# A change to a kernel

A Trainium2 kernel in raw Bass. Each change is traced through the code before it is run; then its result is given, and at the end why.

## The inputs

From the reference program:

~~~python
D_MODEL = 1024
BATCH = 1
SEQ = 1024
DEPTH = 1
D_MIX = D_MODEL
D_RWKV = D_MIX // 2
D_CONV = D_MIX - D_RWKV
HEAD_DIM = 64
N_RWKV_HEADS = D_RWKV // HEAD_DIM
N_CONV_GROUPS = D_CONV // HEAD_DIM
W_LORA = 32
A_LORA = 32
V_LORA = 32
G_LORA = 96
CONV_WIDTH = 31
FFN_CONV_WIDTH = 3
D_FF = 2816
GLU_COLS = 2 * D_CONV
RWKV_COLS = 3 * D_RWKV + W_LORA + A_LORA + G_LORA
COLS_FIRST = GLU_COLS + RWKV_COLS
COLS_REST = COLS_FIRST + V_LORA
RMS_EPS = 1e-6
LN_EPS = 1e-5
GN_EPS = 64e-5
CHUNK = 64
N_META = 16
PAD = CHUNK - N_META
A_KDIM = 128
A_HEADS = D_MODEL // A_KDIM
A_FDIM = A_HEADS * A_KDIM
A_WIDTH = D_MODEL // 2
A_VDIM = A_WIDTH // A_HEADS
POOL_WINDOWS = (2, 4, 8, 16)
B_GROUPS = 4
B_WIDTH = D_MODEL // 2
B_GDIM = B_WIDTH // B_GROUPS
N_BRANCH = 2
SPLITS = (A_FDIM, 2 * A_FDIM, 2 * A_FDIM + A_WIDTH, 2 * A_FDIM + 2 * A_WIDTH,
          2 * A_FDIM + 2 * A_WIDTH + B_WIDTH, 2 * A_FDIM + 2 * A_WIDTH + B_WIDTH + D_MODEL)
CONV_W = 3
EPS = 1e-6
def setup_inputs(seed=0):
    out = dict(first_inputs(seed))
    for name, value in second_inputs(seed + 1).items():
        if name != "x":
            out[name + "_2"] = value
    return out
def setup_inputs(seed=0):
    import zlib
    import numpy as np
    out = dict(_drawn_inputs(seed))
    spreads = {}
    factors = {'decay_up': 3.453,
     'lnx_b': 8.0,
     'cconv_b': 4.359,
     'cln_b': 8.0,
     'ffn_conv_b': 6.46,
     'meta_tokens_2': 4.113,
     'lb_logits_2': 3.359,
     'norm1_g_2': 2.817,
     'b_f_2': 8.0,
     'head_norm_g_2': 5.998,
     'conv_b_2': 64.0,
     'pool_scale_2': 2.812,
     'norm2_g_2': 8.0}
    for name, (base, spread) in spreads.items():
        noise = np.random.default_rng([zlib.crc32(name.encode()), seed]).standard_normal(out[name].shape)
        drawn = base * np.exp(spread * noise) if base else spread * noise
        out[name] = __import__('jax').numpy.asarray(drawn.astype(out[name].dtype))
    for name, factor in factors.items():
        out[name] = (out[name] * factor).astype(out[name].dtype)
    return out
~~~

## The kernel

This version passes the check below. Parts that the changes do not touch are left out, as marked.

~~~python
import itertools
from collections import namedtuple
from contextlib import ExitStack
import concourse.bass as bass
from concourse import mybir
import numpy as np
ALU = mybir.AluOpType
ACT = mybir.ActivationFunctionType
AX = mybir.AxisListType
F32 = mybir.dt.float32
F32R = mybir.dt.float32r
P = 128
T = 1024
# ... lines 14 to 22 left out
THIRDS = [(0, THIRD), (THIRD, THIRD), (2 * THIRD, T2 - 2 * THIRD)]
BY_TILES = [(0, META + 3 * P), (META + 3 * P, 3 * P), (META + 6 * P, 2 * P)]
H = 8
# ... lines 26 to 31 stand in the diff
CONVW = 31
RMS_EPS = 1e-6
PARAMS = [("mu_first", 12), ("decay_w0", 4), ("iclr_a0", 4), ("k_k", 4), ("k_a", 4), ("r_k", 4),
# ... lines 35 to 40 left out
    pieces, first, row = [], {}, 0
    for name, rows in PARAMS:
        first[name] = row
# ... lines 44 to 51 left out
ROW_TILES = -(-ROWS // P)
def shape_constants():
    p, out = np.arange(P), {}
    out["ident"] = np.eye(P)
    out["head_ones"] = (p[:, None] // N == p[None, :] // N).astype(float)
    out["head_sel"] = (p[:, None] // N == np.arange(2)[None, :]).astype(float)
    s, t = (p % C1)[:, None], np.arange(C1)[None, :]
    out["eye"] = (s == t).astype(float)
    out["before"] = (s < t).astype(float)
# ... lines 61 to 66 stand in the diff
    j, f = np.arange(8)[None, :, None], np.arange(P)[None, None, :]
    out["expand"] = ((p[:, None, None] % N // 2 == j) & (f // N == p[:, None, None] % 2)).reshape(P, T).astype(float)
    windows = np.array([2, 4, 8, 16])[:, None]
    rate = windows / np.minimum(np.arange(1, 17)[None, :], windows)
    out["pool_rate"] = np.broadcast_to(rate.reshape(1, 64), (P, 64))
    at, first = 0, {}
    for name, a in out.items():
        first[name] = (at, a.shape[1])
        at += a.shape[1]
    return np.ascontiguousarray(np.concatenate(list(out.values()), axis=1).astype(np.float32)), first
# ... lines 77 to 79 left out
        self.sem, self.names, self.before, self.turn, self.next = sem, list(names), list(names), len(names), 0
    def order(self, names):
        self.before, self.names = self.names, list(names)
# ... lines 83 to 101 left out
MIXED = 196064
# ... lines 103 to 105 left out
CONV_IN = 27168
V_ROWS = 212960
HIDDEN1 = 44032
WEIGHTS1 = 109568
KEPT1 = 138336
# ... lines 111 to 115 left out
        self.nc, self.tag, self.side, self.at, self.ctx = nc, tag, side, at, ExitStack()
# ... lines 117 to 120 left out
    def sb(self, name, shape, dt=F32):
        if self.at is None:
            return self.ctx.enter_context(self.nc.sbuf_tensor(f"{self.tag}_{name}", shape, dt, side=self.side))
        first = -(-self.at // 128) * 128 if dt == F32R else -(-self.at // 32) * 32
        self.at = first + 4 * int(np.prod(shape[1:]))
        return self.nc.alloc_sbuf_tensor_at(f"{self.tag}_{name}", shape, dt, offset=first)
    def ps(self, name, shape, dt=F32):
        return self.ctx.enter_context(self.nc.psum_tensor(f"{self.tag}_{name}", shape, dt))
    def sem(self, name):
        handle = self.nc.alloc_semaphore(f"{self.tag}_{name}")
        self.used.append(handle)
        return handle
# ... lines 133 to 174 left out
    at, n = CONST_AT[name]
    return consts[:, at:at + n]
def first_norm(nc, ins, consts, table, ident, turned, x_src, gain, hi, lo, col_mu, col_landed, following):
    with Scope(nc, "norm1", at=TOKENS1) as s:
# ... lines 179 to 182 left out
        rows = s.sb("rows", [P, ROW_TILES, P])
# ... lines 184 to 306 left out
        self.psum_free = projected.psum_free
# ... lines 308 to 310 left out
    def load(self, sp, n, slot, src, first=False):
# ... lines 312 to 334 left out
def first_projections(nc, ins, table, col_mu, col_landed, hi, lo, c, rkv, low, conv, projected, quarter0):
# ... lines 336 to 341 left out
    with Scope(nc, "proj1", at=WEIGHTS1) as s:
# ... lines 343 to 353 left out
        def source(n):
            if n < GLU:
                return cols(n // 2 * P + (0 if n % 2 else DR))
            kind, j, m = order[n - GLU]
            return cols(U + j * P) if kind == "rkv" else cols(U + 3 * DR + 64 * j, m)
        def rows(n):
# ... lines 360 to 467 left out
def first_taps(nc, dve, table, c, conv, projected):
    todo = iter([(f, t) for f in range(4) for t in range(min(f, 1), CONVW)])
    def taps(n):
        for f, t in itertools.islice(todo, n):
# ... lines 472 to 476 left out
            else:
# ... lines 478 to 480 left out
                nc.vector.scalar_tensor_tensor(conv[:, f, :], c[:, f, t:t + T], table[:, column:column + 1],
                                               conv[:, f, :], ALU.mult, ALU.add).then_inc(projected.tapped, 1)
# ... lines 483 to 498 left out
LEVELS = 6
QTOK = 4 * C1
QUARTERS = T // QTOK
BLOCKS = PAIRS * QTOK // C1
# ... lines 503 to 505 left out
def quarter_pieces():
    order = [(n, 0) for n in ADMIT] + [("lba0", 0), ("lba1", 0)]
    for i in range(QUARTERS):
# ... lines 509 to 512 left out
        scores = [(n, i) for n in ("lk0", "vt0", "lk1", "vt1", "lk2", "bt0", "lk3", "bt1")]
# ... lines 514 to 523 left out
def early_wout_buffers(nc, w, hi, lo, rkv, conv):
    def at(offset, name, dt=F32R):
        return Scope(nc, "wout1", at=offset).sb(name, [P, D], dt)
    raw = [at(offset, f"raw{e}", F32) for e, offset in enumerate(WOUT1_SLOTS[2 * EARLY:])]
    places = [(WOUT1_SLOTS[2 * n], WOUT1_SLOTS[2 * n + 1]) for n in range(EARLY)]
    places += [(WOUT1_LATE[2 * n], WOUT1_LATE[2 * n + 1]) for n in range(KD - EARLY)]
    w_hi, w_lo = ([at(place[part], f"{name}{k}") for k, place in zip(WOUT1_ORDER, places)]
                  for part, name in enumerate(("w_hi", "w_lo")))
# ... lines 532 to 546 stand in the diff
        a, kf, cumt = (kept.sb(n, rows) for n in ("a", "kf", "cumt"))
        p = kept.sb("p", [P, BLOCKS, C1 + 1])
        assert kept.at >= WOUT1_SLOTS[-1] + D * 4
        masks["head_window"] = kept.sb("head_window", [P, CONST_AT["head_window"][1]])
        keep, gn_eps, ln_eps = (kept.sb(n, [P, w]) for n, w in (("keep", 4), ("gn_eps", 1), ("ln_eps", 1)))
        gate_up = kept.sb("gate_up", [P, DR])
        pend = kept.sb("pend", [P, 2, BLOCKS])
        ones, pick = kept.sb("ones", [P, P]), kept.sb("pick", [P, 30])
# ... lines 555 to 561 stand in the diff
        sg, sqd = (late.sb(n, rows) for n in ("sg", "sqd"))
        y = sg
        ar = [at(CONV_IN).sb("ar0", [P, BLOCKS, 2, C1]), late.sb("ar1", [P, BLOCKS, 2, C1])]
        rkf = [at(CONV_IN + (2 + n) * padded).sb(f"rkf{n}", rows) for n in range(2)]
        bt, xtf, lbr, vt = (late.sb(n, inner) for n in ("bt", "xtf", "lbr", "vt"))
        expand, kt = late.sb("expand", [P, T]), late.sb("kt", inner)
        walked = {"bt": (bt, 10), "xtf": (xtf, 4), "lbr": (lbr, 6), "vt": (vt, 8), "kt": (kt, None)}
        lk = late.sb("lk", [P, BLOCKS, 2, C1])
        conv_square_rows = at(late.at).sb("conv_square", [P, T])
        gs, us, grown = (late.sb(n, [P, PAIRS, N]) for n in ("gs", "us", "grown"))
        st = late.sb("st", [P, 2, PAIRS, N])
        y_std, y_inv = (late.sb(n, [C1 + 16, P]) for n in ("y_std", "y_inv"))
        center = late.sb("center", [P, P])
        assert late.at <= slots[0]
# ... lines 576 to 582 stand in the diff
        gu = s.ps("gu", [P, 2, 256])
        sn = s.ps("sn", [P, 512])
# ... lines 585 to 587 left out
        squared, kat_ready, p_ready, pinv_ready, tt_ready, gs_ready, yc_ready, sqd_ready, gb_ready = (
            s.sem(n) for n in ("squared", "kat_ready", "p_ready", "pinv_ready", "tt_ready", "gs_ready", "yc_ready",
                                "sqd_ready", "gb_ready"))
        floored, inv_ready, y_inv_ready = (s.sem(n) for n in ("floored", "inv_ready", "y_inv_ready"))
        t_ready, x_ready, g_ready, u_ready, s_ready, yu_ready = (
# ... lines 593 to 598 stand in the diff
        lm_ready, rkf_ready = s.sem("lm_ready"), s.sem("rkf_ready")
        ones_ready, conv_summed, mean_ready, centred, conv_squared, conv_var, conv_std, conv_inv, conv_spread = (
# ... lines 601 to 603 left out
        wout_landed = [s.sem(f"wout_landed{e}") for e in range(RAWS)]
        wout_hi_ready, wout_lo_ready, src_hi_ready, src_lo_ready = (
# ... lines 606 to 611 stand in the diff
                return tile[:, 8 * b:8 * b + 8, :]
            return rkv[:, row + b, 0:8 * C1].rearrange("p (m n) -> p m n", n=C1)
        def chunk(name, q, hd, m):
            return eight(name, q, m // 8)[hd, m % 8, :]
        def sigmoid_of(q):
            return sg if q else sg0
        def square_of(q):
            return kk if q else sq0
        def spread_of(q):
            return expand if q else expand0
        def level_mask(l, q):
            return lm[l % 2] if q or l else lm00
# ... lines 624 to 627 left out
        def pair_cols(pair):
            return slice(pair * QTOK, (pair + 1) * QTOK)
        def half(h):
            return slice(512 * h, 512 * h + 512)
        def blocks(b):
            return slice(8 * b, 8 * b + 8)
        def rows_of(n, q, h=None):
            return rkv[:, 4 * n:4 * n + 4, toks(q)] if h is None else rkv[:, 4 * n + 2 * h:4 * n + 2 * h + 2, toks(q)]
        def by_pair(t):
# ... lines 637 to 642 stand in the diff
            return e_free[place[name, q][0]]
        def await_piece(eng, name, q):
            b, n = place[name, q]
            eng.wait_ge(e_ready[b], n)
        def await_taken(eng, name, q):
            b, n = place[name, q]
            eng.wait_ge(e_free[b], n)
        def load(sp):
            sp.wait_ge(projected.psum_free, 2)
# ... lines 652 to 660 left out
        def sync(sp):
            sp.wait_ge(projected.product_ready, 22)
            sp.dma_start(run_mask[:], const_of(consts, "chunk_run")).then_inc(run_landed, 16)
            sp.wait_ge(projected.psum_free, 22)
# ... lines 665 to 675 left out
        def gpsimd_pieces(pool):
            def mask_level(l, q):
                for b in range(2):
                    if l >= 2:
                        if l == 2:
                            pool.wait_ge(xt_ready, 10 * q + b + 1)
# ... lines 682 to 695 stand in the diff
                    await_taken(pool, "bon1", q - 2)
                    await_taken(pool, "bon0", q - 2)
                nc.gpsimd.tensor_tensor(by_pair(rkf[q % 2][:]), rows_of(0, q), by_pair(kf[:]), ALU.mult).then_inc(
                    rkf_ready, 1)
            def conv_sum(f):
                pool.wait_ge(projected.tapped, taps_through(f))
                if f > 1:
# ... lines 703 to 711 stand in the diff
                receptance_key(0)
            if n == 21:
# ... lines 714 to 729 stand in the diff
                pool.wait_ge(wout_hi_ready, n + 1)
                pool.wait_ge(st_ready, 4 * (QUARTERS - 1) + n + 1)
                nc.gpsimd.tensor_tensor(wout.w_lo[n][:], wout.raw[n % RAWS][:], wout.w_hi[n][:], ALU.subtract).then_inc(
                    wout_lo_ready, 1)
        def scalar_pieces(act):
            activation = nc.scalar.activation
            def squares(q):
                if q:
                    await_piece(act, "sum", q - 1)
# ... lines 739 to 743 left out
            def key_std(q):
                act.wait_ge(made, 4)
                await_piece(act, "sum", q)
# ... lines 747 to 750 left out
                last.then_inc(taken("sum", q), 1)
            def sigmoids(q, hs=(0, 1)):
                if q:
                    act.wait_ge(b1_ready, q)
                if q >= 3:
                    await_taken(act, "yx1", q - 3)
                    await_taken(act, "yx0", q - 3)
                for h in hs:
                    for name, dst, bias in (("decay", sigmoid_of(q), "decay_w0"), ("iclr", a, "iclr_a0")):
                        await_piece(act, f"{name}{h}", q)
# ... lines 761 to 764 left out
                        last.then_inc(taken(f"{name}{h}", q), 1)
            def key_scale(q):
# ... lines 767 to 769 left out
                for h in range(2):
                    await_taken(act, f"iclr{h}", q)
                for pair in range(PAIRS):
# ... lines 773 to 775 left out
            def decays(q):
                act.wait_ge(scanned, q + 1)
                if q:
                    act.wait_ge(ar_ready, 3 * q)
# ... lines 780 to 794 stand in the diff
            def turns_out(q, turned):
                act.wait_ge(yu_ready, 4 * q)
                for name in turned:
                    for b in range(2):
                        await_piece(act, f"{name}{b}", q)
                        activation(eight(name, q, b), by_chunk(bank(f"{name}{b}", q)), ACT.Copy).then_inc(
                            taken(f"{name}{b}", q), 1)
            def variances(q, scan_next):
# ... lines 803 to 805 left out
                if q:
                    await_taken(act, "gate1", q - 1)
                    await_taken(act, "gate0", q - 1)
                for h in range(2):
                    activation(sqd[:, half(h)], yp[:, h, :], ACT.Square).then_inc(sqd_ready, 1)
                    activation(y[:, half(h)], yp[:, h, :], ACT.Copy).then_inc(yc_ready, 1)
            def result_std(q):
                await_piece(act, "var", q)
# ... lines 814 to 818 left out
                last.then_inc(taken("var", q), 1)
            def gains(q):
                for h in range(2):
                    await_taken(act, f"yx{h}", q)
# ... lines 823 to 869 left out
        def scalar(act):
# ... lines 871 to 921 left out
                if more:
                    scores_out(i + 1)
# ... lines 924 to 929 stand in the diff
            variances(QUARTERS - 1, False)
            result_std(QUARTERS - 1)
            gains(QUARTERS - 1)
        def vector_pieces(dve):
            vec = nc.vector
            def key_inverse(q):
                await_taken(dve, "sum", q)
                vec.tensor_scalar(std[:], std[:], 1e-12, None, ALU.max).then_inc(floored, 1)
                dve.wait_ge(floored, q + 1)
                if q:
                    await_piece(dve, "kkx1", q - 1)
                    await_piece(dve, "kkx0", q - 1)
                vec.reciprocal(inv[:], std[:]).then_inc(inv_ready, 1)
            def key_norm(q):
                for h in range(2):
                    await_piece(dve, f"kkx{h}", q)
# ... lines 946 to 949 left out
                    last.then_inc(taken(f"kkx{h}", q), 1)
            def await_key_norm(q):
                for h in range(2):
                    await_taken(dve, f"kkx{h}", q)
            def scan(q):
                for h in range(2):
                    await_taken(dve, f"decay{h}", q)
# ... lines 957 to 973 left out
            def decayed_receptance(q):
                r = rows_of(0, q).rearrange("p a (c n) -> p a c n", n=C1)
                vec.tensor_tensor(ar[q % 2][:, :, 1, :].rearrange("p (a c) n -> p a c n", a=PAIRS), r,
                                  p[:, :, 1:C1 + 1].rearrange("p (a c) n -> p a c n", a=PAIRS), ALU.mult).then_inc(
# ... lines 978 to 980 left out
                vec.tensor_copy(pend[:, q % 2, :].unsqueeze(2), p[:, :, C1:C1 + 1]).then_inc(ar_ready, 1)
# ... lines 982 to 984 left out
            def removal_key(q):
                dve.wait_ge(ar_ready, 3 * q + 1)
                vec.tensor_tensor(kk[:], kk[:], a[:], ALU.mult).then_inc(b1_ready, 1)
            def undecayed_removal(q):
# ... lines 989 to 992 left out
                vec.tensor_tensor(rows_of(0, q), by_pair(kk[:]), by_pair(cumt[:]), ALU.mult).then_inc(bk_ready, 1)
            def undecayed_key(q):
                dve.wait_ge(pinv_ready, q + 1)
                dve.wait_ge(kf_ready, q + 1)
# ... lines 997 to 1018 stand in the diff
                if n:
                    dve.wait_ge(yu_ready, n)
                vec.tensor_copy(us[:], gu[:, 1, :].rearrange("p (a n) -> p a n", n=N)).then_inc(us_ready, 1)
            def chain_s(c, q):
                n = 4 * q + c
                dve.wait_ge(s_ready, n + 1)
                new = sn[:, 0:PAIRS * N].rearrange("p (a n) -> p a n", n=N)
                decay = pend[:, q % 2, :].rearrange("p (a c) -> p a c", a=PAIRS)[:, :, c:c + 1].broadcast_to((P, PAIRS, N))
# ... lines 1027 to 1034 left out
            def receptance_scores(b, q):
                await_piece(dve, f"lbr{b}", q)
                dve.wait_ge(yu_ready, 4 * q)
                mask = both[:, 1, :].unsqueeze(1).broadcast_to((P, 8, C1))
                vec.tensor_tensor(eight("lbr", q, b), by_chunk(bank(f"lbr{b}", q)), mask, ALU.mult).then_inc(
                    taken(f"lbr{b}", q), 1)
            def key_scores(n, q):
                await_piece(dve, f"lk{n}", q)
                mask = both[:].unsqueeze(1).broadcast_to((P, 4, 2, C1))
                vec.tensor_tensor(lk[:, 4 * n:4 * n + 4], bank(f"lk{n}", q).rearrange("p (m x n) -> p m x n", x=2, n=C1),
                                  mask, ALU.mult).then_inc(taken(f"lk{n}", q), 1)
            def result_inverse(q):
                await_taken(dve, "var", q)
                if q:
                    await_piece(dve, "yx1", q - 1)
                    await_piece(dve, "yx0", q - 1)
                vec.reciprocal(y_inv[:], y_std[:]).then_inc(y_inv_ready, 1)
            def normed(h, q):
                await_piece(dve, f"yx{h}", q)
                dve.wait_ge(yc_ready, 2 * q + h + 1)
                vec.tensor_tensor(sqd[:, half(h)], bank(f"yx{h}", q), y[:, half(h)], ALU.mult).then_inc(
                    taken(f"yx{h}", q), 1)
            def bonus(h, q):
                await_piece(dve, f"bon{h}", q)
                vec.tensor_tensor(rows_of(2, q, h), by_pair(bank(f"bon{h}", q)), rows_of(2, q, h), ALU.mult).then_inc(
                    taken(f"bon{h}", q), 1)
            def with_bonus(h, q):
                dve.wait_ge(gb_ready, 2 * q + h + 1)
                await_taken(dve, f"bon{h}", q)
                vec.tensor_tensor(by_pair(sqd[:, half(h)]), by_pair(sqd[:, half(h)]), rows_of(2, q, h), ALU.add).then_inc(
                    sum_ready, 1)
            def gated(h, q):
                await_piece(dve, f"gate{h}", q)
# ... lines 1068 to 1139 left out
                vec.scalar_tensor_tensor(center[:], masks["head_ones"][:], -1.0 / N, ident[:], ALU.mult, ALU.add).then_inc(
                    made, 1)
# ... lines 1142 to 1166 left out
                    last = vec.tensor_scalar(rk_ones[:, pair, :], masks["head_ones"][:], col("r_k", pair), None, ALU.mult)
# ... lines 1168 to 1237 left out
        def tensor_pieces(pe):
            mm = nc.tensor.matmul
            def start_piece(name, q):
                b, n = place[name, q]
                if n > 1:
                    pe.wait_ge(e_free[b], n - 1)
                return e[:, b, :]
            def end_piece(last, name, q):
                last.then_inc(e_ready[place[name, q][0]], 1)
            def low_rank(name, h, q):
                rows, n, up = {"decay": (slice(0, 32), 0, ups), "iclr": (slice(32, 64), 0, ups),
# ... lines 1249 to 1272 left out
            def bonus(h, q):
# ... lines 1274 to 1279 left out
                end_piece(last, f"bon{h}", q)
            def source(n, m, q):
                return rkv[:, 4 * n + m // 4, toks(q, m % 4)]
            def scores(name, ms, n, q, x):
                width = C1 * (x.stop - x.start)
                out = start_piece(name, q)
                for i, m in enumerate(ms):
                    for hd in heads:
# ... lines 1288 to 1293 stand in the diff
                    pe.wait_ge(made, 5)
                turned = center if name == "vt" else ident
                for i in range(8):
                    for hd in heads:
                        last = mm(out[hd, i * C1:(i + 1) * C1], source(n, 8 * b + i, q)[hd], turned[hd, hd],
# ... lines 1299 to 1322 stand in the diff
            def out_gu(which, hd, pair):
                return gu[hd, which, pair * N:(pair + 1) * N]
            def chain_g_keys(c, q):
                n = 4 * q + c
                if c == 0:
                    for k in range(4):
                        await_taken(pe, f"lk{k}", q)
                    for b in range(2):
                        await_taken(pe, f"vt{b}", q)
                if n:
                    pe.wait_ge(us_ready, n)
                for pair, m, hd in each(c):
                    last = mm(out_gu(0, hd, pair), lk[hd, m, 0, :], chunk("vt", q, hd, m), start=pair == 0, stop=n == 0,
                              skip_group_check=True)
                if n == 0:
                    last.then_inc(g_ready, 1)
            def chain_g_state(c, q):
# ... lines 1340 to 1343 left out
                for pair, m, hd in each(c):
                    last = mm(out_gu(0, hd, pair), ar[q % 2][hd, m, 0, :], st[hd, n % 2, pair, :], start=False, stop=True,
                              skip_group_check=True)
                last.then_inc(g_ready, 1)
            def chain_between(c, q):
                n = 4 * q + c
                if c == 0:
                    for name in ("bt", "kt"):
                        for b in range(2):
                            await_taken(pe, f"{name}{b}", q)
# ... lines 1354 to 1357 left out
                for pair, m, hd in each(c):
                    mm(sn[hd, pair * N:(pair + 1) * N], kt[hd, m, :], chunk("vt", q, hd, m), start=pair == 0, stop=False,
                       skip_group_check=True)
                for pair, m, hd in each(c):
                    out = yp[hd, m // 8, (m % 8) * C1:(m % 8 + 1) * C1]
                    if n:
                        mm(out, st[hd, n % 2, pair, :], ar[q % 2][hd, m, 1, :], start=m % 8 == 0, stop=False,
                           skip_group_check=True)
                    mm(out, chunk("vt", q, hd, m), lk[hd, m, 1, :], start=n == 0 and m % 8 == 0, stop=False,
                       skip_group_check=True)
            def chain_u(c, q):
                n = 4 * q + c
# ... lines 1370 to 1375 stand in the diff
                last.then_inc(u_ready, 1)
            def chain_s(c, q):
                n = 4 * q + c
                pe.wait_ge(us_ready, n + 1)
                for pair, m, hd in each(c):
                    last = mm(sn[hd, pair * N:(pair + 1) * N], chunk("bt", q, hd, m), us[hd, pair, :], start=False, stop=True,
                              skip_group_check=True)
                last.then_inc(s_ready, 1)
                if c == 0:
                    for b in range(2):
                        await_taken(pe, f"lbr{b}", q)
# ... lines 1387 to 1401 left out
                head_sum("var", q, sqd)
            def result_spread(q):
# ... lines 1404 to 1413 stand in the diff
                for h in range(2):
                    last = mm(yp[:, h, :], ones[:], channel_sum[:, half(h)], start=True, stop=True)
# ... lines 1416 to 1424 left out
            def conv_spreads():
                pe.wait_ge(conv_inv, 1)
                pe.wait_ge(expand_landed, 16)
                for j in range(8):
                    rows, r = row_set(j // 4), j % 4
# ... lines 1430 to 1435 left out
        def early_tensor(pe, n):
# ... lines 1437 to 1445 left out
            if n == 15:
                pe.wait_ge(consts_landed, CONSTS_LANDED)
# ... lines 1448 to 1579 left out
def project_and_norm(nc, tag, w, hi, lo, x, ident, gain, x_src, following, post_gain=None, x_dst=None,
# ... lines 1581 to 1586 left out
    with Scope(nc, tag, at=WOUT1_REST if early else STAGE) as s:
# ... lines 1588 to 1621 left out
        psum_free = s.sem("psum_free") if post_gain is not None else x_ready
# ... lines 1623 to 1627 left out
        def rows(n):
# ... lines 1629 to 1634 left out
        def bank(n):
            return out[(n + tiles) % 2] if mixed else out[n % 3]
# ... lines 1637 to 1862 left out
def feed_forward(nc, tag, ins, table, ident, hi, lo, f, second, post_gain, out_dst, x_src=None, gain=None, meta_src=None,
# ... lines 1864 to 1893 left out
    with Scope(nc, tag, at=STAGE if second else STAGE1) as s:
# ... lines 1895 to 1918 left out
        first_half, last_half = slice(c0, c0 + 512), slice(c0 + 512, c0 + T)
# ... lines 1920 to 2112 left out
        BLOCKS = {"T1": (T1, 0), "T2": (T2_, 1), "T3": (T3, 2), "T4": (T4, 3)}
# ... lines 2114 to 2159 left out
        def gpsimd(pool):
            tt = nc.gpsimd.tensor_tensor
# ... lines 2162 to 2835 left out
UNITS = 4
# ... lines 2837 to 2853 left out
    first = 3 * len(FIRST_BLOCKS) + 3 * u + sum(s < u for s in LONGER)
# ... lines 2855 to 2878 left out
def mixer2(nc, ins, consts, table, ident, hi, lo, proj, oa, ob, join, branch):
# ... lines 2880 to 2885 left out
    with Scope(nc, "mix2", at=STAGE) as s:
# ... lines 2887 to 2893 left out
        s.at = STAGE + 4 * D
        w_hi = [h.sb(f"w_hi{e}", [P, KD, P], F32R) for e, h in enumerate((slot, s))]
        w_lo = [h.sb(f"w_lo{e}", [P, KD, P], F32R) for e, h in enumerate((slot, s))]
        masks = s.sb("masks", [P, 8, C1])
# ... lines 2898 to 2908 left out
        at = [0]
# ... lines 2910 to 2917 left out
        at[0] = 0
# ... lines 2919 to 2972 left out
        def bank(name, n):
            return e[:, place[name, n][0], :]
        def taken(name, n):
            return e_free[place[name, n][0]]
        def await_piece(eng, name, n):
            b, count = place[name, n]
            eng.wait_ge(e_ready[b], count)
        def await_taken(eng, name, n):
            b, count = place[name, n]
            eng.wait_ge(e_free[b], count)
# ... lines 2983 to 3007 left out
        def gpsimd(pool):
            tt = nc.gpsimd.tensor_tensor
# ... lines 3010 to 3190 left out
        def vector(dve):
# ... lines 3192 to 3233 left out
            def double(u, l):
# ... lines 3235 to 3237 left out
                inner, outer = (sizes[:, :, j, :].broadcast_to((P, n // (4 * c), 2, c)) for j in (slice(1, 3), slice(0, 4, 3)))
# ... lines 3239 to 3245 left out
            def whole_tiles(u):
                near, far, keys_, queries_ = (halves(t, C1) for t in (
# ... lines 3248 to 3265 left out
            def mask(u, i):
# ... lines 3267 to 3286 left out
                for x in range(2 if i < FULL2 else 1):
                    rows = slice(C1 * x, C1 * x + C1) if i < FULL2 else slice(0, n)
# ... lines 3289 to 3394 left out
        def start_piece(pe, name, n):
            b, c = place[name, n]
            if c > 1:
                pe.wait_ge(e_free[b], c - 1)
            return e[:, b, :]
        def end_piece(last, name, n):
            last.then_inc(e_ready[place[name, n][0]], 1)
# ... lines 3402 to 3419 left out
        def tensor(pe):
# ... lines 3421 to 3445 left out
            def scores(u, i):
                g, n = number(u, i), size(i)
                pe.wait_ge(tree_ready, tree(u, TREE - 1))
                if g >= 2:
                    pe.wait_ge(masked, g - 1)
                cs = in_unit(i)
                keys_, queries_ = k[:, u % 2, cs], q[:, (u // UNITS) % 2, i * P:i * P + n]
                parts = [slice(0, C1), slice(C1, P)] if i < FULL2 else [slice(0, TAIL2)]
                for l in range(7 if i < FULL2 else 5):
                    lhs = keys_ if l == 0 else z[u % 2][:, l - 1, cs]
                    rhs = queries_ if l == 0 else z[u % 2][:, l - 1, cs]
                    for own_ in parts:
                        c = (l + 1) * C1
                        dst, src = sc[own_, g % 2, c:c + own_.stop - own_.start], rhs[:, own_]
                        if g >= 2 and l and i < FULL2:
                            dst, src = later_halves(dst, 1 << (l - 1)), later_halves(src, 1 << (l - 1))
                        last = mm(dst, lhs[:, own_], src, start=True, stop=True, skip_group_check=True)
                    if l == 2 and i < FULL2:
                        zz = z[u % 2][:, LEVELS2 - 1, cs]
                        mm(sc[0:C1, g % 2, 0:C1], zz[:, 0:C1], zz[:, C1:P], start=True, stop=True, skip_group_check=True)
                last.then_inc(sc_ready, 1)
            def outputs(u, i):
# ... lines 3468 to 3481 left out
                if i == FULL2:
                    pe.wait_ge(state_ready, h * FULL2 + i)
                    mm(out[hp, u % 2, c:c + n], vt[0:n, i, hp], mk[g % 2][0:n, 0, 0:n], start=False, stop=False,
                       skip_group_check=True)
# ... lines 3486 to 3576 left out
    def at(offset, name, shape, dt=F32):
        return Scope(nc, "branch", at=offset).sb(name, shape, dt)
# ... lines 3579 to 3592 left out
        s.sem(n) for n in ("o_hi_ready", "o_lo_ready", "w_hi_ready", "w_lo_ready"))
    product_ready, gated, mixed, mix_hi_ready, mix_lo_ready = (
        s.sem(n) for n in ("product_ready", "gated", "mixed", "mix_hi_ready", "mix_lo_ready"))
# ... lines 3596 to 3658 left out
        vec = nc.vector
# ... lines 3660 to 3689 left out
        first = [blk1.sb(n, [P, KD, T], F32R) for n in ("hi", "lo")]
        second = [blk2.sb(n, [P, KD, T2P], F32R)[:, :, 0:T2] for n in ("hi", "lo")]
# ... lines 3692 to 3704 left out
        projected = Projected(*(m.sem(n) for n in Projected._fields))
# ... lines 3706 to 3723 left out
    kept = Scope(nc, "mixed2", at=MIXED)
# ... lines 3725 to 3763 left out
~~~

## The check

Each version is built for the chip and then run in the instruction-level simulator with its race detector on. The run must end, and the outputs must be finite and agree with the reference within bounds. A version can fail by a data race, a semaphore race, a deadlock, NaN or inf, wrong values, a read of memory that it has not written, or a refusal by the build. The simulator fills memory that was never written with NaN and refuses most reads of bytes that still belong to an earlier tile.

## Change 1, to the kernel above

~~~diff
--- before.py
+++ after.py
@@ -26,6 +26,7 @@
 N = 64
 C1 = 64
 NC1 = T // C1
+HALF = C1 // 2
 PAIRS = H // 2
 DR = H * N
 F1 = 2816
@@ -61,6 +62,10 @@
     out["upto"] = (s <= t).astype(float)
     out["levels"] = np.concatenate(
         [((s >> l) + 1 == (t >> l)) & ((s >> l) % 2 == 0) for l in range(6)], axis=1).astype(float)
+    p32, j32 = (p % HALF)[:, None], np.arange(HALF)[None, :]
+    out["inner"] = np.concatenate(
+        [((p32 >> l) + 1 == (j32 >> l)) & ((p32 >> l) % 2 == 0) for l in range(5)]
+        + [p32 == j32, p[:, None] % C1 < HALF], axis=1).astype(float)
     out["chunk_run"] = np.broadcast_to((np.arange(T) % C1 != 0).astype(float), (P, T))
     n = np.arange(30)[None, :]
     out["head_window"] = (n - 14 == p[:, None] // N).astype(float)
@@ -532,15 +537,17 @@
     return EarlyWout(w, raw, w_hi, w_lo, hi, lo, [t[:, f, :] for t in (rkv, conv) for f in range(4)])
 def recurrence1(nc, ins, consts, table, ident, rkv, low, c, conv, projected, wout):
     place = quarter_pieces()
-    CONSTS_LANDED = 16 * 8
+    CONSTS_LANDED = 16 * 7
     with Scope(nc, "rec1") as s:
         def at(offset):
             return Scope(nc, "rec1", at=offset)
-        rows, inner = [P, PAIRS * QTOK], [P, BLOCKS, C1]
+        rows, inner, narrow = [P, PAIRS * QTOK], [P, BLOCKS, C1], [P, BLOCKS, HALF]
         kept = at(KEPT1)
         masks = {}
-        for name in ("head_ones", "levels", "eye"):
+        for name in ("head_ones", "inner"):
             masks[name] = kept.sb(name, [P, CONST_AT[name][1]])
+        kept.at = KEPT1 + 4 * (P + 6 * C1 + C1)
+        eye, upper = masks["inner"][:, 5 * HALF:6 * HALF], masks["inner"][:, 6 * HALF:6 * HALF + 1]
         both = kept.sb("both", [P, 2, C1])
         std, inv = (kept.sb(n, [C1 + 16, P]) for n in ("std", "inv"))
         ups = kept.sb("ups", [P, DR])
@@ -555,7 +562,8 @@
         padded = 4 * (CONVW - 1 + T)
         slots = [WEIGHTS1 + n * KD * P * 4 for n in range(7)]
         lba, xt, lm1, xx, lm0, kk, tt = (at(slots[n]).sb(name, shape) for n, (name, shape) in enumerate((
-            ("lba", inner), ("xt", inner), ("lm1", inner), ("xx", inner), ("lm0", inner), ("kk", rows), ("tt", inner))))
+            ("lba", [P, 2, BLOCKS, HALF]), ("xt", narrow), ("lm1", narrow), ("xx", narrow), ("lm0", narrow), ("kk", rows),
+            ("tt", inner))))
         late = at(HIDDEN1 + 3 * 4 * P)
         rk_ones = late.sb("rk_ones", [P, PAIRS, P])
         run_mask = late.sb("run_mask", [P, T])
@@ -576,7 +584,7 @@
         conv_squares, channel_sum, lm = [conv_square_rows, sqd, sg, sqd], sqd, [lm0, lm1]
         sg0, sq0, run_mask0, expand0 = (at(V_ROWS + 4 * T * n).sb(f"{name}0", rows)
                                         for n, name in enumerate(("sg", "sq", "run_mask", "expand")))
-        lm00 = at(V_ROWS + 12 * T).sb("lm00", inner)
+        lm00 = at(V_ROWS + 12 * T).sb("lm00", narrow)
         lv = s.ps("lv", [P, 2, 512])
         e = s.ps("e", [P, 2, 512])
         yp = s.ps("yp", [P, 2, 512])
@@ -593,6 +601,7 @@
             s.sem(n) for n in ("t_ready", "x_ready", "g_ready", "u_ready", "s_ready", "yu_ready"))
         xx_ready, xt_ready, xtf_ready, us_ready, grown_ready, st_ready = (
             s.sem(n) for n in ("xx_ready", "xt_ready", "xtf_ready", "us_ready", "grown_ready", "st_ready"))
+        first_rows_ready, eye_ready = s.sem("first_rows_ready"), s.sem("eye_ready")
         scanned, kf_ready, ar_ready, b1_ready, bk_ready, sum_ready = (
             s.sem(n) for n in ("scanned", "kf_ready", "ar_ready", "b1_ready", "bk_ready",
                                "sum_ready"))
@@ -606,6 +615,8 @@
             s.sem(n) for n in ("wout_hi_ready", "wout_lo_ready", "src_hi_ready", "src_lo_ready"))
         mean = yp[:].rearrange("p a b -> p (a b)")
         heads = [slice(0, N), slice(N, P)]
+        first_half, last_half = (slice(0, HALF), slice(HALF, C1))
+        quads = [slice(HALF * n, HALF * n + HALF) for n in range(4)]
         def eight(name, q, b):
             tile, row = walked[name]
             if q < QUARTERS - 1 or row is None:
@@ -637,6 +648,8 @@
             return t.rearrange("p (a n) -> p a n", n=QTOK)
         def by_chunk(t):
             return t.rearrange("p (m n) -> p m n", n=C1)
+        def by_half(t):
+            return t.rearrange("p (m n) -> p m n", n=HALF)
         def bank(name, q):
             return e[:, place[name, q][0], :]
         def taken(name, q):
@@ -682,14 +695,25 @@
                         else:
                             pool.wait_ge(t_ready, 10 * q + 2 * (l - 3) + b + 1)
                     elif l == 0:
-                        await_taken(pool, f"lba{b}", q)
+                        await_taken(pool, "lba0", q)
                         if q:
                             pool.wait_ge(t_ready, 10 * (q - 1) + 6 + b + 1)
                     elif q:
-                        pool.wait_ge(t_ready, 10 * (q - 1) + 8 + b + 1)
-                    mask = masks["levels"][:, l * C1:(l + 1) * C1].unsqueeze(1).broadcast_to((P, 8, C1))
-                    nc.gpsimd.tensor_tensor(level_mask(l, q)[:, blocks(b), :], lba[:, blocks(b), :], mask,
+                        pool.wait_ge(t_ready, 10 * (q - 1) + 4 + b + 1)
+                    mask = masks["inner"][:, l * HALF:(l + 1) * HALF].unsqueeze(1).broadcast_to((P, 8, HALF))
+                    nc.gpsimd.tensor_tensor(level_mask(l, q)[:, blocks(b), :], lba[:, 0, blocks(b), :], mask,
                                             ALU.mult).then_inc(lm_ready, 1)
+            def unit_columns():
+                pool.wait_ge(projected.psum_free, 22)
+                nc.gpsimd.tensor_copy(tt[:, :, last_half], eye.unsqueeze(1).broadcast_to((P, BLOCKS, HALF))).then_inc(
+                    eye_ready, 1)
+            def first_columns(q):
+                for b in range(2):
+                    pool.wait_ge(xt_ready, 10 * q + 8 + b + 1)
+                    if q:
+                        pool.wait_ge(u_ready, 4 * q)
+                    nc.gpsimd.tensor_scalar(eight("xtf", q, b)[:, :, first_half], xt[:, blocks(b), :], upper, None,
+                                            ALU.mult).then_inc(first_rows_ready, 1)
             def receptance_key(q):
                 pool.wait_ge(kf_ready, q + 1)
                 if q >= 2:
@@ -703,9 +727,9 @@
                     pool.wait_ge(conv_summed, f - 1)
                 nc.gpsimd.tensor_tensor(channel_sum[:], conv[:, 0, :] if f == 1 else channel_sum[:], conv[:, f, :],
                                         ALU.add).then_inc(conv_summed, 1)
-            return mask_level, receptance_key, conv_sum
+            return mask_level, unit_columns, first_columns, receptance_key, conv_sum
         def early_gpsimd(pool, n):
-            mask_level, receptance_key, conv_sum = gpsimd_pieces(pool)
+            mask_level, unit_columns, first_columns, receptance_key, conv_sum = gpsimd_pieces(pool)
             if n == 19:
                 pool.wait_ge(projected.psum_free, 18)
                 pool.wait_ge(projected.tapped, taps_through(2))
@@ -714,16 +738,18 @@
                 pool.wait_ge(consts_landed, CONSTS_LANDED)
                 mask_level(0, 0)
         def gpsimd(pool):
-            mask_level, receptance_key, conv_sum = gpsimd_pieces(pool)
+            mask_level, unit_columns, first_columns, receptance_key, conv_sum = gpsimd_pieces(pool)
             pool.wait_ge(projected.product_ready, 22)
             mask_level(1, 0)
             mask_level(2, 0)
+            unit_columns()
             for f in range(1, 4):
                 conv_sum(f)
             for i in range(QUARTERS):
-                for l in range(LEVELS):
+                for l in range(LEVELS - 1):
                     if i or l >= 3:
                         mask_level(l, i)
+                first_columns(i)
                 if i + 1 < QUARTERS:
                     receptance_key(i + 1)
             for n in range(EARLY):
@@ -780,15 +806,16 @@
                 activation(p[:, :, 1:C1 + 1], by_chunk(cumt[:]), ACT.Exp, scale=-HALF_E).then_inc(p_ready, 1)
                 activation(cumt[:], cumt[:], ACT.Exp, scale=HALF_E).then_inc(pinv_ready, 1)
             def scores_out(q):
-                for b in range(2):
-                    await_piece(act, f"lba{b}", q)
-                    if q:
-                        act.wait_ge(lm_ready, 12 * q)
-                    activation(lba[:, blocks(b), :], by_chunk(bank(f"lba{b}", q)), ACT.Copy).then_inc(
-                        taken(f"lba{b}", q), 1)
+                for x in range(2):
+                    await_piece(act, f"lba{x}", q)
+                    if q and x == 0:
+                        act.wait_ge(lm_ready, 10 * q)
+                    if q and x:
+                        act.wait_ge(t_ready, 10 * q)
+                    activation(lba[:, x], by_half(bank(f"lba{x}", q)), ACT.Copy).then_inc(taken(f"lba{x}", q), 1)
             def level_out(l, b, q):
                 act.wait_ge(t_ready, 10 * q + 2 * (l - 1) + b + 1)
-                activation(tt[:, blocks(b), :], by_chunk(lv[:, b, :]), ACT.Copy).then_inc(tt_ready, 1)
+                activation(tt[:, blocks(b), first_half], by_half(lv[:, b, 0:8 * HALF]), ACT.Copy).then_inc(tt_ready, 1)
             def chain_g(c, q):
                 act.wait_ge(g_ready, 4 * q + c + 1)
                 activation(gs[:], gu[:, 0, :].rearrange("p (a n) -> p a n", n=N), ACT.Copy).then_inc(gs_ready, 1)
@@ -924,6 +951,8 @@
             for c in range(4):
                 chain_g(c, QUARTERS - 1)
                 k = WOUT1_ORDER[c]
+                if c == 0:
+                    act.wait_ge(first_rows_ready, 2 * QUARTERS)
                 nc.scalar.activation(wout.hi[:, k, :], wout.sources[k], ACT.Copy).then_inc(src_hi_ready, 1)
                 act.wait_ge(wout_landed[c % RAWS], 16 * (c // RAWS + 1))
                 nc.scalar.activation(wout.w_hi[c][:], wout.raw[c % RAWS][:], ACT.Copy).then_inc(wout_hi_ready, 1)
@@ -997,22 +1026,23 @@
                 await_key_norm(q)
                 vec.tensor_tensor(rows_of(1, q), by_pair(kf[:]), by_pair(cumt[:]), ALU.mult).then_inc(bk_ready, 1)
             def first_level(b, q):
-                eye = masks["eye"][:].unsqueeze(1).broadcast_to((P, 8, C1))
-                dve.wait_ge(lm_ready, 12 * q + b + 1)
-                vec.tensor_tensor(xt[:, blocks(b), :], level_mask(0, q)[:, blocks(b), :], eye, ALU.add).then_inc(xt_ready, 1)
+                dve.wait_ge(lm_ready, 10 * q + b + 1)
+                if q:
+                    dve.wait_ge(first_rows_ready, 2 * (q - 1) + b + 1)
+                vec.tensor_tensor(xt[:, blocks(b), :], level_mask(0, q)[:, blocks(b), :],
+                                  eye.unsqueeze(1).broadcast_to((P, 8, HALF)), ALU.add).then_inc(xt_ready, 1)
                 dve.wait_ge(xt_ready, 10 * q + b + 1)
                 vec.transpose(xx[:, blocks(b), :], xt[:, blocks(b), :]).then_inc(xx_ready, 1)
             def level_sum(l, b, q):
                 dve.wait_ge(x_ready, 10 * q + 2 * (l - 1) + b + 1)
-                vec.tensor_tensor(xx[:, blocks(b), :], by_chunk(lv[:, b, :]), xx[:, blocks(b), :], ALU.add).then_inc(
+                vec.tensor_tensor(xx[:, blocks(b), :], by_half(lv[:, b, 0:8 * HALF]), xx[:, blocks(b), :], ALU.add).then_inc(
                     xx_ready, 1)
             def level_turn(l, b, q):
                 dve.wait_ge(xx_ready, 10 * q + 2 * l + b + 1)
                 vec.transpose(xt[:, blocks(b), :], xx[:, blocks(b), :]).then_inc(xt_ready, 1)
             def last_level(b, q):
                 dve.wait_ge(x_ready, 10 * q + 8 + b + 1)
-                vec.tensor_tensor(eight("xtf", q, b), by_chunk(lv[:, b, :]), xt[:, blocks(b), :], ALU.add).then_inc(
-                    xtf_ready, 1)
+                vec.tensor_copy(eight("xtf", q, b)[:, :, last_half], by_half(lv[:, b, 0:8 * HALF])).then_inc(xtf_ready, 1)
             def chain_u(c, q):
                 n = 4 * q + c
                 dve.wait_ge(u_ready, n + 1)
@@ -1288,6 +1318,16 @@
                         last = mm(out[hd, i * width:(i + 1) * width], source(n, m, q)[hd], ar[q % 2][hd, m, x, :],
                                   start=True, stop=True, skip_group_check=True)
                 end_piece(last, name, q)
+            def inner_scores(x, q):
+                out = start_piece(f"lba{x}", q)
+                for m in range(BLOCKS):
+                    for n in range(2 if x else 4):
+                        hd, to = heads[n if x else n // 2], quads[2 * n if x else n]
+                        keys_ = first_half if x or n % 2 == 0 else last_half
+                        last = mm(out[to, m * HALF:(m + 1) * HALF], source(0, m, q)[hd, keys_],
+                                  ar[q % 2][hd, m, 0, last_half if x or n % 2 else first_half], start=True, stop=True,
+                                  skip_group_check=True)
+                end_piece(last, f"lba{x}", q)
             def turn(name, b, n, q):
                 out = start_piece(f"{name}{b}", q)
                 if name == "vt":
@@ -1299,24 +1339,39 @@
                                   start=True, stop=True, skip_group_check=True)
                 end_piece(last, f"{name}{b}", q)
             def level_t(l, b, q):
-                pe.wait_ge(lm_ready, 12 * q + 2 * l + b + 1)
+                if l < LEVELS - 1:
+                    pe.wait_ge(lm_ready, 10 * q + 2 * l + b + 1)
+                else:
+                    await_taken(pe, "lba1", q)
                 pe.wait_ge(xx_ready, 10 * q + 2 * (l - 1) + b + 1)
                 if l == 1 and q:
                     pe.wait_ge(xtf_ready, 2 * (q - 1) + b + 1)
                 for i in range(8):
-                    for hd in heads:
-                        last = mm(lv[hd, b, i * C1:(i + 1) * C1], lm[l % 2][hd, 8 * b + i, :], xx[hd, 8 * b + i, :],
-                                  start=True, stop=True, skip_group_check=True)
+                    m = 8 * b + i
+                    if l < LEVELS - 1:
+                        for rows_ in quads:
+                            last = mm(lv[rows_, b, i * HALF:(i + 1) * HALF], lm[l % 2][rows_, m, :], xx[rows_, m, :],
+                                      start=True, stop=True, skip_group_check=True)
+                    else:
+                        for rows_, to in (quads[0:2], quads[2:4]):
+                            last = mm(lv[to, b, i * HALF:(i + 1) * HALF], lba[rows_, 1, m, :], xx[rows_, m, :],
+                                      start=True, stop=True, skip_group_check=True)
                 last.then_inc(t_ready, 1)
             def level_x(l, b, q):
                 pe.wait_ge(tt_ready, 10 * q + 2 * (l - 1) + b + 1)
                 pe.wait_ge(xt_ready, 10 * q + 2 * (l - 1) + b + 1)
+                if l == LEVELS - 1 and q == 0:
+                    pe.wait_ge(eye_ready, 1)
                 for i in range(8):
                     m = 8 * b + i
-                    first, second = (xt, tt) if l < LEVELS - 1 else (tt, xt)
-                    for hd in heads:
-                        last = mm(lv[hd, b, i * C1:(i + 1) * C1], first[hd, m, :], second[hd, m, :], start=True, stop=True,
-                                  skip_group_check=True)
+                    if l < LEVELS - 1:
+                        for rows_ in quads:
+                            last = mm(lv[rows_, b, i * HALF:(i + 1) * HALF], xt[rows_, m, :], tt[rows_, m, first_half],
+                                      start=True, stop=True, skip_group_check=True)
+                    else:
+                        for hd, rows_ in ((heads[0], quads[1]), (heads[1], quads[3])):
+                            last = mm(lv[hd, b, i * HALF:(i + 1) * HALF], tt[rows_, m, :], xt[rows_, m, :],
+                                      start=True, stop=True, skip_group_check=True)
                 last.then_inc(x_ready, 1)
             def each(c):
                 return [(pair, 4 * pair + c, hd) for pair in range(PAIRS) for hd in heads]
@@ -1370,6 +1425,7 @@
                 pe.wait_ge(gs_ready, n + 1)
                 if c == 0:
                     pe.wait_ge(xtf_ready, 2 * q + 2)
+                    pe.wait_ge(first_rows_ready, 2 * q + 2)
                 for pair, m, hd in each(c):
                     last = mm(out_gu(1, hd, pair), chunk("xtf", q, hd, m), gs[hd, pair, :], start=True, stop=True,
                               skip_group_check=True)
@@ -1404,10 +1460,10 @@
                 pe.wait_ge(y_inv_ready, q + 1)
                 for h in range(2):
                     spread("yx", h, q, y_inv)
-            def removal_scores(b, q):
+            def removal_scores(x, q):
                 pe.wait_ge(bk_ready, 2 * q + 1)
                 pe.wait_ge(ar_ready, 3 * q + 1)
-                scores(f"lba{b}", range(8 * b, 8 * b + 8), 0, q, slice(0, 1))
+                inner_scores(x, q)
             def conv_mean():
                 pe.wait_ge(ones_ready, 4)
                 pe.wait_ge(conv_summed, 3)
~~~

### Trace

1. Inventory, in diff order.
- `HALF = 32`; constant `inner`, 5·32 + 32 + 1 = 193 columns.
- `CONSTS_LANDED` 128 to 112; masks `levels` and `eye` give way to `inner`, with `kept.at` set by hand.
- `lba` becomes [P,2,16,32]; `xt`, `lm0`, `lm1`, `xx`, `lm00` become [P,16,32]; `tt` stays [P,16,64].
- New semaphores `first_rows_ready`, `eye_ready`; `lm_ready` goes from 12 to 10 per quarter.
- GpSimd: `mask_level` narrowed, `unit_columns` and `first_columns` added, level 5 mask dropped.
- ScalarE: `scores_out`, `level_out`, one wait before the first `wout.hi` write.
- VectorE: `first_level`, `level_sum`, `last_level`.
- PE: `inner_scores`, `level_t`, `level_x`, a wait in `chain_u`, `removal_scores`.

2. Constants and space. The old masks took 128 + 384 + 64 floats; `kept.at = KEPT1 + 4 * (P + 6 * C1 + C1)` restores that end, so later `kept` tiles do not move. `inner` needs 772 bytes inside the former 1792. Each narrowed slot holds 2048 bytes, `lba` and `tt` 4096, against a pitch of 8·128·4 = 4096. One mask transfer fewer agrees with 8 becoming 7; the loading loop is left out.

3. Does the algebra still give the 64×64 result? Levels 0 to 4 stay inside 32×32 diagonal blocks, since level 4 joins 16-blocks. `lba0` places head 0 first/first in quad 0, last/last in quad 1, and head 1 in quads 2 and 3. The `inner` masks use `p % 32`, which fits. VectorE transposes 32×32 blocks, the unit of `xt` and `xx`. `level_t` gives lmᵀ·xx and `level_x` xtᵀ·tt, as before, per quad.

4. Level 5. `for rows_, to in (quads[0:2], quads[2:4])` unpacks to (quad 0, quad 1) and (quad 2, quad 3). So `lv[quad1]` = Bᵀ·X11ᵀ = (X11·B)ᵀ, B being `lba[:, 1]` with first-half keys and last-half queries. `level_out` puts it in `tt[quad1, m, first_half]`; `last_half` is the identity. `level_x` multiplies the 64-wide `tt[quad1]`, transposed, by `xt[quad1]`, giving rows [X11·B·X22; X22]. That is the last 32 columns of xt + xt·lm5·xt. `first_columns` writes X11 above and zero below through `upper`. All 64 columns come out right.

5. Are unwritten rows read? `inner_scores(1, q)` writes only quads 0 and 2 of the `e` bank, but `activation(lba[:, x], by_half(...))` reads all 128 partitions. Quads 1 and 3 hold what an earlier piece left. Before lba at quarter 0 come decay, iclr and kkx pieces, read as 512-column halves over whole tiles, so old finite values are expected; the bank assignment is in left-out lines. Level 5 reads only quads 0 and 2 of `lba[:, 1]`, so the leftovers go nowhere. Likewise `level_out(5)` copies quads 0 and 2 of `lv`, which level 4 filled over columns 0:256, and `tt` quads 0 and 2 are not used at level 5.

6. Operands on PE. Tiles have K = 32 or 64 at partitions 0, 32, 64, 96 and outputs at those starts; the Trainium skill's TensorE page allows 0/32/64/96 for both. Does a PSUM collision arise from different row tiles in one bank? The PSUM page puts that error at the same bank × quadrant. Inner levels pair row tile i with quad i. In `inner_scores`, row tile 0 writes quads 0 and 1, row tile 64 quads 2 and 3. Within each of its two products level 5 also keeps them apart, and PE's waits on `xx_ready` and `tt_ready` stand between one product and the next. Each `start=True` clears bits only, and no column accumulates afterwards.

7. `lm_ready`. Five levels × two halves = 10. `first_level` waits 10q + b + 1; `level_t` 10q + 2l + b + 1, last at l = 4: 10q + 9 and 10q + 10. Rewrites: `lm0` at q+1 waits t_ready 10q + 7 + b, level 4's read; `lm1` waits 10q + 5 + b, level 3's read. Level 2 waits on `xt_ready` 10q + b + 1, levels 3 and 4 on levels 1 and 2. No reader is overtaken.

8. `lba` reuse. Half 0 is overwritten after `lm_ready` 10q, all masks of q−1. Half 1 waits `t_ready` 10q, level 5's second half of q−1. Readers: `mask_level` awaits lba0, level 5 awaits lba1. Can the stricter `t_ready` wait deadlock? It needs `level_out(4)` of the previous quarter earlier on ScalarE. `scores_out(i + 1)` stands under `if more:` late in the quarter loop, but the surrounding order is left out. Nothing printed shows a cycle.

9. `xt` and `xtf`. `first_columns(q)` waits xt_ready 10q + 9 + b: two from `first_level` and two from each of four turns make 10. `first_level(q+1)` waits first_rows_ready 2q + b + 1 before overwriting `xt`. The PE read of `xt` at level 5 precedes `x_ready`, which `last_level` waits on in the same VectorE queue. For the `xtf` rewrite GpSimd waits u_ready 4q, all chain_u reads of q−1. At q = 3 the target is `rkv` rows 4 and 5, columns 0:512, the keys of quarters 0 and 1; u_ready 12 follows PE reads of those. `chain_u` waits for xtf_ready and first_rows_ready at 2q + 2.

10. `tt` identity. `unit_columns` waits `psum_free` 22, so the projections' use of that slot has finished. PE waits `eye_ready` at q = 0, and `level_out` touches only `first_half`, so the identity survives all quarters. The copy and the `tensor_scalar` are SBUF-only, legal on GpSimd, and `upper` is a [P,1] fp32 scalar. `mask_level(0, 0)` already waited for the constants on that queue.

11. `lv` reuse. `level_t` waits `xx_ready` after `level_sum`, `level_x` waits `tt_ready`, and level 1 of q+1 waits `xtf_ready` 2q + b + 1, so a bank is never written while read.

12. GpSimd progress. For i = 1, `first_columns` needs u_ready 4, fed by first_rows_ready 2 from i = 0; `receptance_key(2)` comes after. The chains of quarter 0 need nothing later in this queue. At i = 3 it needs u_ready 12, fed likewise. No cycle.

13. Tail. The output-weight tiles reuse kept and slot memory, and GpSimd is now the last reader of `upper` and one more reader of `xt`. ScalarE waits `first_rows_ready` 8 ahead of its first `wout.hi` and `w_hi` writes; `w_lo` also waits `wout_hi_ready`. The waits ahead of the raw loads lie in left-out lines; `raw` takes the slots after the first 2·EARLY, and no overlap can be shown.

14. No fault follows from the printed lines. The riskiest new access is GpSimd's late read of `xt` and `upper` with its write of half of `xtf`; `first_rows_ready` in `first_level`, `chain_u` and ScalarE's tail closes it. What remains is unseen order around `scores_out` and the raw loads. The forecast is a pass.

Verdict before the run: it passes the check (chance of passing: 77 in 100).

### Result

The version passed the check. It also gave the right result on a Trainium2 chip.

## Why change 1 passed

A near version deadlocked:

~~~text
DeadlockException: Deadlock detected!
simulate(): machine quiescent with 7 timeline(s) still parked — deadlock:
  The program has branches, so an instruction said to be still to come may never run.
  Core 0: DVE is stuck at I-7559 (EventSemaphore, just before kernel.py:989): rec1_consts_landed (Sem106) is 112 and must be >= 128. Everything found on this core that adds to it has run; SP I-203 (DMACopy, kernel.py:673) is the last in program order.
[cut]
~~~

From that version to this one:

~~~diff
--- before.py
+++ after.py
@@ -538,5 +538,5 @@
 def recurrence1(nc, ins, consts, table, ident, rkv, low, c, conv, projected, wout):
     place = quarter_pieces()
-    CONSTS_LANDED = 16 * 8
+    CONSTS_LANDED = 16 * 7
     with Scope(nc, "rec1") as s:
         def at(offset):
~~~

The easiest place to break is the count of constant loads. `for name in ("head_ones", "levels", "eye"):` became `("head_ones", "inner")`, so there is one mask tile fewer to load. The loading loop is left out, but the message supplies the count.

The near version differs only in keeping `CONSTS_LANDED = 16 * 8`. DVE stood at `rec1_consts_landed` with 112, needing 128, and everything found that adds to it had run. 112 is 7 · 16: seven transfers, each adding 16. The passing version waits for `16 * 7`. It must also not wait for less. The Trainium skill's page on DMA says that a DMA increments its semaphore by 16 and that only the full count shows that all data has landed; 112 is the whole total, so no wait passes early.

The rule, from the code and the message: the threshold must equal 16 times the loads that remain. The other risk, GpSimd's late read of `xt` and `upper` and its write of half of `xtf`, is guarded by `first_rows_ready`: `first_level` waits for it before it overwrites `xt`, `chain_u` before it reads `xtf`, and ScalarE waits for `2 * QUARTERS`, which is 8, before its first `wout.hi` write. Removing those waits was not run.

The trace in hindsight. The forecast was right. Step 2 decided the case that the near version tests: "One mask transfer fewer agrees with 8 becoming 7". The message confirms it, since 7 · 16 = 112 arrived where 128 was awaited. Step 2 on the loading loop, step 5 on what the `e` bank held earlier, step 8 on the order around `scores_out`, and step 13 on the raw loads rested on left-out lines. The pass settles these doubts for the simulator, and the chip gave the right result as well. Step 14 named another access as the riskiest; no run here tests that access with its waits removed.

To carry over. When a change merges or drops constant tiles that are loaded by DMA, recount the transfers and compare 16 times that number with every wait on their shared semaphore: too high a threshold waits for ever, and one below the full count does not show that all the data has landed.
